# A change to a kernel

A Trainium2 kernel in raw Bass. Each change is traced through the code before it is run; then its result is given, and at the end why.

## The inputs

From the reference program:

~~~python
D_MODEL = 1024
BATCH = 1
SEQ = 1024
DEPTH = 1
CHUNK = 64
N_MEM = 256
RMS_EPS = 1e-6
NEG_INF = -1e30
D_FF = 2816
ML_HEADS = 4
ML_DV = D_MODEL // 8
ML_DQK = ML_DV // 2
ML_V_W = ML_HEADS * ML_DV
ML_QK_W = ML_HEADS * ML_DQK
CONV_W = 4
SW_QHEADS = 8
SW_KVHEADS = 2
SW_DH = 64
SW_Q_W = SW_QHEADS * SW_DH
SW_KV_W = SW_KVHEADS * SW_DH
WINDOW = 128
WIN_CHUNKS = WINDOW // CHUNK
ROPE_THETA = 500000.0
ROT_DIM = SW_DH // 4
MX_HEADS = 4
MX_DH = 128
MX_W = MX_HEADS * MX_DH
N_BRANCH = 3
IN_SIZES = (ML_QK_W, ML_QK_W, ML_V_W, ML_HEADS, ML_HEADS, ML_V_W,
            SW_Q_W, SW_KV_W, SW_KV_W, MX_W, N_BRANCH * D_MODEL)
IN_TOTAL = int(sum(IN_SIZES))
IN_SPLITS = [int(s) for s in np.cumsum(IN_SIZES)[:-1]]
kernel_name = "hybrid_mlstm_swa_memattn_macaron"
~~~

The reference program's inputs, by name, type and shape:

~~~text
x: float32 [1, 1024, 1024]
mem: float32 [1, 256, 1024]
positions: int32 [1, 1024]
ffn1_norm: float32 [1, 1024]
ffn1_w_in: float32 [1, 1024, 5632]
ffn1_w_out: float32 [1, 2816, 1024]
mix_norm: float32 [1, 1024]
mem_norm: float32 [1, 1024]
w_in: float32 [1, 1024, 5896]
b_gate: float32 [1, 3072]
ml_conv_q: float32 [1, 4, 256]
ml_conv_k: float32 [1, 4, 256]
ml_b_i: float32 [1, 4]
ml_b_f: float32 [1, 4]
ml_out_norm: float32 [1, 512]
sw_q_norm: float32 [1, 64]
sw_k_norm: float32 [1, 64]
sw_sinks: float32 [1, 8]
mx_w_kv: float32 [1, 1024, 1024]
mx_q_norm: float32 [1, 128]
mx_k_norm: float32 [1, 128]
w_br_ml: float32 [1, 512, 1024]
w_br_sw: float32 [1, 512, 1024]
w_br_mx: float32 [1, 512, 1024]
w_out: float32 [1, 1024, 1024]
ffn2_norm: float32 [1, 1024]
ffn2_w_in: float32 [1, 1024, 5632]
ffn2_w_out: float32 [1, 2816, 1024]
~~~

## The kernel

This version passes the check below. Parts that the changes do not touch are left out, as marked.

~~~python
import math
from contextlib import ExitStack
import numpy as np
import concourse.bass as bass
from concourse import mybir
F32 = mybir.dt.float32
F32R = mybir.dt.float32r
I32 = mybir.dt.int32
ALU = mybir.AluOpType
ACT = mybir.ActivationFunctionType
AX = mybir.AxisListType
P = 128
D = 1024
KD = D // P
T = 1024
HT = T // 2
FF = 2816
NF = FF // P
NPAIR = NF // 2
NMEM = 256
NG = 24
# ... lines 22 to 31 left out
B_GATE1 = B_MIX1 + N_MIX1
GATES1 = 12
B_MIX2 = B_GATE1 + GATES1
N_MIX2 = 13
B_GATE2 = B_MIX2 + N_MIX2
B_MERGE = B_GATE2 + NG - GATES1
# ... lines 38 to 40 left out
for _n, _w in (("ffn1", KD), ("mix", KD), ("ffn2", KD), ("mem", KD), ("bgate", NG), ("convq", 8),
               ("convk", 8), ("mlnorm", 4), ("swq", 1), ("swk", 1), ("mxq", 1), ("mxk", 1),
               ("sink", SWH), ("bi", 1), ("bf", 1), ("inv", 1), ("eps", 1)):
    COLS[_n] = (sum(w for _, w in COLS.values()), _w)
NCOL = sum(w for _, w in COLS.values())
C_ID, C_ONE, C_BLK, C_PERM, C_MASK = (P * i for i in range(5))
# ... lines 47 to 53 left out
def build(nc, xT, memT, pos, wts, cols_d, const_d, sel_d, out):
    with ExitStack() as top:
# ... lines 56 to 61 left out
            def sb(name, shape, dt=F32):
                return st.enter_context(nc.sbuf_tensor(name, shape, dt, side=side))
            return st, sb
        gate_scr = nc.dram_tensor("gate_scr", (NG, P, T), F32, kind="Internal").ap()
        x_scr = nc.dram_tensor("x_scr", (P, KD, T), F32, kind="Internal").ap()
        base, sb = era("left")
# ... lines 68 to 74 left out
        def col(name, i=0, p0=0, p1=P):
            c = COLS[name][0] + i
            return cols[p0:p1, c:c + 1]
        ident = cst[:, C_ID:C_ID + P]
        ones = cst[:, C_ONE:C_ONE + P]
# ... lines 80 to 83 left out
        eh, sb = era("left")
        h_hi = sb("h_hi", [P, KD, T], F32R)
        h_lo = sb("h_lo", [P, KD, T], F32R)
        em_, sb = era("left")
        mh_hi = sb("mh_hi", [P, KD, NMEM], F32R)
        mh_lo = sb("mh_lo", [P, KD, NMEM], F32R)
        def ffn_buffers(tag, sb):
            return dict(
                u_hi=sb("u_hi" + tag, [P, 2, T], F32R), u_lo=sb("u_lo" + tag, [P, 2, T], F32R),
                sa=sb("sa" + tag, [P, 2, HT]), uf=sb("uf" + tag, [P, 2, 2, HT]),
                sq=sb("sq" + tag, [P, 4, HT]), hf=sb("hf" + tag, [P, 2, HT]), rs=sb("rs" + tag, [P, 2, HT]))
        e1, sb = era("right")
# ... lines 96 to 99 left out
        ey, sb = era("right")
        y_c = sb("y_c", [P, 4, T])
        y_b = sb("y_b", [P, 4, T])
        m1, sb = era("right")
# ... lines 104 to 119 left out
        gst1 = [sb(f"gst1_{i}", [P, HT]) for i in range(2)]
# ... lines 121 to 128 left out
        m2, sb = era("right")
        y_a = sb("y_a", [P, 4, T])
        m2b, sb = era("right")
# ... lines 132 to 136 left out
        m2d, sb = era("right")
# ... lines 138 to 143 left out
        m2e, sb = era("right")
# ... lines 145 to 155 left out
        wvx = sb("wvx", [P, 4, 2 * P])
        num_sb = sb("num_sb", [P, 4 * P])
        c_st = sb("c_st", [P, MLH, 2 * P])
        gst2 = [sb(f"gst2_{i}", [P, HT]) for i in range(2)]
        m2e.close()
        m2b.close()
        eh.close()
# ... lines 163 to 170 stand in the diff
        gt = {g: sb(f"gt_{g}", [P, T]) for g in ("c0", "b0", "a0", "a1", "c1", "b1")}
        mg_hi = sb("mg_hi", [P, 2, T], F32R)
        mg_lo = sb("mg_lo", [P, 2, T], F32R)
        mg = sb("mg", [P, 2, T])
        mtmp = sb("mtmp", [P, HT])
        eg.close()
        eyh.close()
        e2, sb = era("left")
# ... lines 179 to 183 left out
        bank = [top.enter_context(nc.psum_tensor(f"bank{i}", [P, HT], F32)) for i in range(4)]
        wide = [top.enter_context(nc.psum_tensor(f"wide{i}", [P, 2 * HT], F32)) for i in range(2)]
        bank += [wide[i // 2][:, (i % 2) * HT:(i % 2 + 1) * HT] for i in range(4)]
        bank = [b if i >= 4 else b[:, :] for i, b in enumerate(bank)]
# ... lines 188 to 194 left out
        gate_stored = [sem(f"gate_stored{i}") for i in range(2)]
# ... lines 196 to 202 left out
        u_hi_ready, u_ready, o_full, x_added = sem("u_hi_ready"), sem("u_ready"), sem("o_full"), sem("x_added")
        block = top.enter_context(nc.Block())
        def half(t):
            return slice(t * HT, (t + 1) * HT)
        PAIRS = {"ffn1": 0, "merge": NPAIR, "ffn2": NPAIR + 4}
        BY_FEATURE = [(k, t) for k in range(KD) for t in range(2)]
        BY_HALF = [(k, t) for t in range(2) for k in range(KD)]
        NORM_ORDER = [BY_FEATURE, BY_HALF, BY_HALF]
        norm_bank = [bank[3], bank[4]]
        def out_signal(order, n, pair, o):
            last0 = max(i for i, (k, _) in enumerate(order) if k < KD // 2)
            if o in (last0, 15):
                return block_done, n + (2 if o == 15 else 1)
            return o_full, pair * 14 + (o + 1 - (o > last0))
# ... lines 217 to 228 left out
        def done(j):
            return j + 2
# ... lines 231 to 249 left out
        ml_small, row_init = sem("ml_small"), sem("row_init")
        y_split, yh_ready, m_full, m_prod, gated = (sem(n) for n in ("y_split", "yh_ready", "m_full", "m_prod", "gated"))
        waited = sem("waited")
        def apart(eng):
            eng.sem_inc(waited, 1)
        STEP = 4
# ... lines 256 to 266 stand in the diff
                act.wait_ge(gate_full, g + 1)
            else:
                act.wait_ge(block_done, n + 1)
            act.wait_ge(gate_stored[t], g * 16 + 16)
            apart(act)
            act.activation(gst[t][:, :], bank[t], ACT.Tanh, bias=cols[:, bass.ds(g + COLS["bgate"][0], 1)],
                           scale=0.5).then_inc(gate_done, 1)
            act.wait_ge(gate_done, g * 2 + (t + 3))
            act.dma_start(gate_scr[bass.ds(g, 1), :, half(t)].rearrange("a p n -> p (a n)"), gst[t][:, :]
                          ).then_inc(gate_stored[t], 16)
# ... lines 277 to 290 left out
        def mix1_pe(pe, feature_group, first_blocks):
            def stats(s):
                pe.wait_ge(psq_ready, s + 1)
                rhs, c, w = (ones[:, 0:1], s, 1) if s < 4 else (blk2, 4 + 2 * (s - 6), 2)
# ... lines 295 to 298 left out
            def both_halves(stationary, src, done_sem):
                for t in range(2):
                    mm = pe.matmul(w1[:, half(t)], stationary, src[:, half(t)], start=True, stop=True)
                mm.then_inc(done_sem, 1)
            for f in range(N_MIX1):
                n = B_MIX1 + f
                if f == 0:
                    first_blocks(1, n, bank, (p_full, p_full), h_hi, h_lo)
                elif 4 <= f < 12:
# ... lines 308 to 311 left out
                    mm = feature_group(bank[mix1_bank(f, 0) % 4][:, 0:NMEM], n % 2, mh_hi, mh_lo, slice(0, NMEM))
                    mm.then_inc(block_done, 1)
                elif f > 1:
                    pe.wait_ge(split_ready, n + 1)
                    for t in range(2):
# ... lines 317 to 319 left out
                        mm = feature_group(bank[mix1_bank(f, t) % 4], n % 2, h_hi, h_lo, half(t))
# ... lines 321 to 323 left out
                if f == 9:
                    pe.wait_ge(psq_ready, 5)
                    both_halves(ones, sqs[0], c_sum)
# ... lines 327 to 349 left out
            with pe.Fori(0, NT // STEP) as i:
                for u in range(STEP):
# ... lines 352 to 364 left out
                    gate_group(pe, feature_group, *gate_at(B_GATE1, 0, i, u, 0))
# ... lines 366 to 380 left out
                                               kv_st[64 * g:64 * g + 64, 0, 64 * w:64 * w + P], start=u != 0, stop=u != 0 or (c == 3 and w == 1),
                                               skip_group_check=True)
                    mm.then_inc(s2_done, 1)
                    gate_group(pe, feature_group, *gate_at(B_GATE1, 0, i, u, 1))
                    pe.wait_ge(mx_p_ready, done(j))
                    for h in range(MXH):
# ... lines 387 to 392 stand in the diff
                    mm.then_inc(sw_turned, 1)
                    pe.wait_ge(mx_pt, done(j))
                    pe.wait_ge(v_win_ready, done(j))
                    for h in range(MXH):
                        for kk in range(2):
# ... lines 398 to 404 stand in the diff
                        for w in range(2):
                            mm = pe.matmul(b3[64 * g:64 * g + 64, :, 64 * w:64 * w + 64], v_win[:, w, 64 * g:64 * g + 64],
                                           pt_sw[:, 4 * g:4 * g + 4, 64 * w:64 * w + 64], start=True, stop=True)
                    mm.then_inc(sw_out, 1)
        def mix1_act(act):
            act.wait_ge(x_saved, 16)
            act.wait_ge(h_ready, 32)
            act.dma_start(pos_i, pos).then_inc(pos_in, 16)
            def square(s, src, copied, used):
# ... lines 414 to 416 left out
                act.activation(sqs[s % 2], src, ACT.Square).then_inc(psq_ready, 1)
# ... lines 418 to 424 left out
            act.activation(pt_mxf, w1, ACT.Sqrt, bias=col("eps"), scale=1.0 / P).then_inc(c_rms, 1)
# ... lines 426 to 430 left out
            act.activation(pt_mxf, w1, ACT.Sqrt, bias=col("eps"), scale=1.0 / 64).then_inc(k_rms, 1)
# ... lines 432 to 435 left out
            act.activation(rq[:, :, 0:4], st[:, :, 0:4], ACT.Sqrt, bias=col("eps"), scale=1.0 / P).then_inc(rq_rms, 1)
            act.activation(rq[:, :, 4:12], st[:, :, 4:12], ACT.Sqrt, bias=col("eps"), scale=1.0 / 64).then_inc(rq_rms, 1)
# ... lines 438 to 441 left out
            for t in range(2):
                act.sem_inc(gate_stored[t], 16)
            with act.Fori(0, NT // STEP) as i:
                for u in range(STEP):
# ... lines 446 to 454 left out
                    gate_tanh(act, *gate_at(B_GATE1, 0, i, u, 0), gst1)
# ... lines 456 to 458 left out
                    for h in range(SWH):
                        c = 4 + 2 * (h % 4) + h // 4
                        ins = act.activation(p_sw[:, h, :], w1[:, h * P:(h + 1) * P], ACT.Exp, bias=nb_sw[:, h:h + 1],
                                             scale=rq_st[:, c:c + 1], accum_out=sum_sw[:, h:h + 1])
                    ins.then_inc(sw_exp, 1)
                    gate_tanh(act, *gate_at(B_GATE1, 0, i, u, 1), gst1)
# ... lines 465 to 477 stand in the diff
        def mix1_dve(dve):
            step = [0]
            def chain(ins):
                ins.then_inc(own, 1)
                step[0] += 1
                dve.wait_ge(own, step[0])
            def evac(f):
                halves = range(1 if 4 <= f < 12 else 2)
                for t in halves:
                    dst = (y_c[:, f, half(t)] if f < 4 else ck[:, f - 4, :] if f < 8 else p_mx[:, f - 8, :] if f < 12
                           else y_b[:, f - 13, half(t)] if 13 <= f < 17
                           else kv_all[:, f // 17, 64 + t * HT:64 + (t + 1) * HT])
                    dve.wait_ge(*mix1_full(f, t))
                    src = bank[mix1_bank(f, t) % 4]
                    dve.tensor_copy(dst, src if len(halves) == 2 else src[:, 0:NMEM]).then_inc(p_free, 1)
            def angles(table, turn, count):
                chain(dve.tensor_scalar(pt_mxf, p_mxf, 1.0 / (2 * math.pi), turn, ALU.mult, ALU.add))
                chain(dve.tensor_scalar(pt_mxf, pt_mxf, ROUND, ROUND, ALU.add, ALU.subtract))
                src = p_mxf
                for part in (PI2_A, PI2_B, PI2_C):
                    chain(dve.scalar_tensor_tensor(table[:, :], pt_mxf, -part, src, ALU.mult, ALU.add))
                    src = table[:, :]
# ... lines 500 to 507 left out
            chain(dve.tensor_scalar(gains[:, 0:1], col("swq"), 64 ** -0.5, None, ALU.mult))
            chain(dve.scalar_tensor_tensor(gains[:, 1:2], col("mxq"), float(P) ** -0.5, col("mxk"), ALU.mult, ALU.mult))
# ... lines 510 to 513 left out
            chain(dve.tensor_scalar(p_mxf, rope_c[:, :], col("inv"), None, ALU.mult))
# ... lines 515 to 522 left out
            dve.scalar_tensor_tensor(ckf, ckf, gains[:, 1:2], pt_mxf, ALU.mult, ALU.mult).then_inc(ck_ready, 1)
# ... lines 524 to 528 left out
            dve.scalar_tensor_tensor(k_raw, k_raw, col("swk"), pt_mxf, ALU.mult, ALU.mult).then_inc(k_norm, 1)
# ... lines 530 to 534 left out
            chain(dve.tensor_tensor(pt_mxf, w1, rope_s[:, :], ALU.mult))
            chain(dve.tensor_tensor(k_raw, k_raw, rope_c[:, :], ALU.mult))
# ... lines 537 to 547 left out
            with dve.Fori(0, NT // STEP) as i:
                for u in range(STEP):
# ... lines 550 to 553 left out
                    dve.tensor_scalar(q_sw[:, :, :], tile_of(y_b, j), gains[:, 0:1], None, ALU.mult).then_inc(q_sw_ready, 1)
# ... lines 555 to 562 left out
                    dve.scalar_tensor_tensor(nb_mx[:, :], m_mx[:, :], -1.0, rq_st[:, 0:4], ALU.mult, ALU.mult).then_inc(mx_bias, 1)
                    dve.tensor_tensor(q_tmp[:, :, :], bank[3].rearrange("p (a b) -> p a b", a=4),
                                      rope_s[:, bass.ds(j * P, P)].unsqueeze(1).broadcast_to([P, 4, P]), ALU.mult).then_inc(rope_t, 1)
                    dve.wait_ge(q_sw_ready, done(j))
                    dve.tensor_tensor(q_rot[:, :, :], q_sw[:, :, :],
                                      rope_c[:, bass.ds(j * P, P)].unsqueeze(1).broadcast_to([P, 4, P]), ALU.mult).then_inc(rope_x, 1)
# ... lines 569 to 574 left out
                    dve.tensor_tensor(p_mx[:, :, :], p_mx[:, :, :], ri_mx[:, :].unsqueeze(2).broadcast_to([P, MXH, NMEM]),
                                      ALU.mult).then_inc(mx_p_ready, 1)
# ... lines 577 to 581 left out
                    dve.tensor_tensor(m_sw[:, :].rearrange("p (g i) -> p g i", g=2), m_sw[:, :].rearrange("p (g i) -> p g i", g=2),
                                      rqt, ALU.mult).then_inc(sw_small, 1)
# ... lines 584 to 587 left out
                    dve.tensor_scalar(nb_sw[:, :], m_sw[:, :], -1.0, None, ALU.mult).then_inc(sw_small, 1)
# ... lines 589 to 594 left out
                    dve.tensor_tensor(p_sw[:, :, :], p_sw[:, :, :], ri_sw[:, :].unsqueeze(2).broadcast_to([P, SWH, P]),
                                      ALU.mult).then_inc(sw_p_ready, 1)
        cw_turned, cwt_ready = sem("cw_turned"), sem("cwt_ready")
        o_free, conv_step, ml_silu, q_scaled, zi_ready, zabs, row_ln, row_step, row_arg, row_exp, y_a_gain = (sem(n) for n in (
            "o_free", "conv_step", "ml_silu", "q_scaled", "zi_ready", "zabs", "row_ln", "row_step", "row_arg", "row_exp",
            "y_a_gain"))
        (ml_staged, v_staged, b_rows, b_kqv, qd_ready, e_arg, e_exp, e_masked, sc_ready, em_copied, kv_tok, wv_done,
         numden, c_upd, num_copied, den_abs, num_sq, c_new, dn_ready, d2_ready, ms_done, t_ready, t_ok, t_root,
         t_inv, y_norm, y_a_done) = [lsem(n) for n in (
            "ml_staged", "v_staged", "b_rows", "b_kqv", "qd_ready", "e_arg", "e_exp", "e_masked", "sc_ready", "em_copied",
            "kv_tok", "wv_done", "numden", "c_upd", "num_copied", "den_abs", "num_sq", "c_new", "dn_ready", "d2_ready",
            "ms_done", "t_ready", "t_ok", "t_root", "t_inv", "y_norm", "y_a_done")]
        dabs = wvx[:, 0:2, :].rearrange("p a b -> p (a b)")
        sqn = wvx[:, 2:4, :].rearrange("p a b -> p (a b)")
# ... lines 609 to 611 left out
        def mix2_pe(pe, feature_group):
            pe.wait_ge(gate_done, 2 + 2 * GATES1)
            pe.wait_ge(y_b_done, done(NT - 1))
            for f in range(N_MIX2):
                n = B_MIX2 + f
                pe.wait_ge(split_ready, n + 1)
                for t in range(2):
                    q = 2 * f + t
                    if f >= 11:
                        pe.wait_ge(o_free, 2 * (f - 11) + t + 1)
                    else:
                        pe.wait_ge(p_free, 28 + q - 3 if q >= 4 else 28)
                    mm = feature_group(bank[q % 4], n % 2, h_hi, h_lo, half(t))
# ... lines 625 to 630 left out
            pe.wait_ge(o_free, 8)
            pe.wait_ge(sel_in, 16)
            for s in (b_rows, b_kqv, numden, c_upd, ms_done):
                pe.sem_inc(s, 1)
            with pe.Fori(0, NT // STEP) as i:
                for u in range(STEP):
# ... lines 637 to 659 left out
                    gate_group(pe, feature_group, *gate_at(B_GATE2, GATES1, i, u, 0))
# ... lines 661 to 663 left out
                    pe.matmul(bank[7], ones, ml_e[:, :, :].rearrange("p a b -> p (a b)"), start=True, stop=False, skip_group_check=True)
# ... lines 665 to 668 left out
                        pe.matmul(bank[2][:, h * P:(h + 1) * P], vs[:, h, :], ml_e[:, h, :], start=True, stop=False)
                        mm = pe.matmul(bank[2][:, h * P:(h + 1) * P], c_st[:, h, 0:P], qd[:, h // 2, :],
                                       start=False, stop=True)
                    mm.then_inc(numden, 1)
                    pe.wait_ge(wv_done, done(j))
                    for h in range(MLH):
                        r = 64 * (h % 2)
# ... lines 676 to 684 stand in the diff
                act.wait_ge(gate_stored[t], 16 * (GATES1 + 1))
            act.wait_ge(y_b_done, done(NT - 1))
            for f in range(4):
                act.wait_ge(conv_step, 4 * (f + 1))
                act.activation((ml_q if f < 2 else ml_k)[:, f % 2, :], cacc[:, :], ACT.Silu).then_inc(ml_silu, 1)
            act.wait_ge(zi_ready, 4)
# ... lines 691 to 695 left out
            act.activation(lrow, lrow, ACT.Ln, bias=ones[0:4, 0:1]).then_inc(row_ln, 1)
# ... lines 697 to 703 left out
            for f in range(9, 13):
                for t in range(2):
# ... lines 706 to 709 left out
                    act.activation(y_a[:, f - 9, half(t)], bank[(2 * f + t) % 4], ACT.Sigmoid).then_inc(o_free, 1)
            for s in (v_staged, e_exp, em_copied, kv_tok, num_copied, den_abs, num_sq, d2_ready, t_root):
# ... lines 712 to 715 left out
            with act.Fori(0, NT // STEP) as i:
                for u in range(STEP):
# ... lines 718 to 733 left out
                    gate_tanh(act, *gate_at(B_GATE2, GATES1, i, u, 0), gst2)
                    if u:
                        root(j - 1)
                        act.wait_ge(y_a_done, prev(j))
                    act.wait_ge(numden, done(j))
                    act.activation(num_sb[:, :], bank[2], ACT.Copy).then_inc(num_copied, 1)
                    act.wait_ge(c_upd, done(j))
# ... lines 741 to 751 stand in the diff
                dve.wait_ge(gate_stored[t], 16 * (GATES1 + 1))
            dve.wait_ge(y_b_done, done(NT - 1))
            inits = [(cpad[0][:, 0:3], 0.0), (cpad[1][:, 0:3], 0.0), (rows[:, :], 0.0), (cw[:, :], 0.0),
                     (reset[:, :], 1.0), (mst[:, :], 0.0)]
            for k, (where, value) in enumerate(inits):
                dve.memset(where, value).then_inc(row_init, 1)
# ... lines 758 to 764 left out
            for f in range(4):
# ... lines 766 to 772 left out
                for s, tap in enumerate((3, 2, 1, 0)):
                    w = col("convq" if f < 2 else "convk", 4 * (f % 2) + tap)
                    if s == 0:
                        dve.tensor_scalar(cacc[:, :], pad[:, tap:tap + T], w, None, ALU.mult).then_inc(conv_step, 1)
                    else:
                        dve.wait_ge(conv_step, 4 * f + s)
                        dve.scalar_tensor_tensor(cacc[:, :], pad[:, tap:tap + T], w, cacc[:, :], ALU.mult, ALU.add
                                                 ).then_inc(conv_step, 1)
            dve.wait_ge(ml_silu, 2)
            dve.tensor_scalar(ml_q[:, :, :], ml_q[:, :, :], 64 ** -0.5, None, ALU.mult).then_inc(q_scaled, 1)
            for t in range(2):
# ... lines 784 to 786 left out
                dve.tensor_scalar(zrow[:, half(t)], b[32:36, :], col("bf", 0, 32, 36), None, ALU.add).then_inc(zi_ready, 1)
                dve.tensor_scalar(irow[:, half(t)], b[0:4, :], col("bi", 0, 0, 4), None, ALU.add).then_inc(zi_ready, 1)
# ... lines 789 to 794 left out
            dve.tensor_tensor_scan(lrow, reset[:, :], zrow, 0.0, ALU.mult, ALU.add).then_inc(row_step, 1)
# ... lines 796 to 800 left out
            dve.tensor_copy(mst[:, 1:NT].unsqueeze(2), by_chunk(mrow)[:, 0:NT - 1, P - 1:P]).then_inc(row_step, 1)
            dve.wait_ge(row_step, 6)
            r_c, c_c = by_chunk(rows[0:4, :]), by_chunk(cw[0:4, :])
            dve.tensor_tensor(by_chunk(zrow), r_c, mst[:, :].unsqueeze(2).broadcast_to([4, NT, P]), ALU.add).then_inc(row_arg, 1)
            dve.tensor_tensor(by_chunk(irow), c_c, r_c[:, :, P - 1:P].broadcast_to([4, NT, P]), ALU.add).then_inc(row_arg, 1)
            for f in range(5, 9):
# ... lines 807 to 816 stand in the diff
            turned = bank[4][:, 0:36 * NT].rearrange("p (c r) -> p c r", r=36)
            for k in range(2):
                dve.tensor_copy(cwt[:, :, 4 * k:4 * k + 4], turned[:, :, 32 * k:32 * k + 4]).then_inc(cwt_ready, 1)
# ... lines 820 to 825 stand in the diff
                dve.sem_inc(s, 1)
            def finish(j):
                dve.wait_ge(t_root, done(j))
                dve.reciprocal(t_sb[:, :], t_sb[:, :]).then_inc(t_inv, 1)
                dve.wait_ge(t_inv, done(j))
                dve.tensor_tensor(num_sb[:, :], num_sb[:, :], t_sb[:, :], ALU.mult).then_inc(y_norm, 1)
                dve.wait_ge(y_norm, done(j))
                dve.tensor_tensor(tile_of(y_a, j), tile_of(y_a, j), by_chunk(num_sb[:, :]), ALU.mult).then_inc(y_a_done, 1)
            with dve.Fori(0, NT // STEP) as i:
                for u in range(STEP):
# ... lines 836 to 847 left out
                    dve.tensor_tensor(qd[:, :, :], tile_of(ml_q, j), by_chunk(bank[4][:, 0:2 * P]), ALU.mult).then_inc(qd_ready, 1)
# ... lines 849 to 853 left out
                    dve.tensor_tensor(ml_e[:, :, :], ml_e[:, :, :], mask.unsqueeze(1).broadcast_to([P, MLH, P]), ALU.mult
# ... lines 855 to 857 left out
                    dve.tensor_tensor(ml_e[:, :, :], ml_e[:, :, :], by_chunk(bank[5]), ALU.mult).then_inc(sc_ready, 1)
                    dve.wait_ge(kv_tok, done(j))
                    dve.tensor_tensor(wvx[:, :, 0:P], vs[:, :, :], cw_st[:, 4:8].unsqueeze(2).broadcast_to([P, MLH, P]), ALU.mult)
# ... lines 861 to 864 left out
                    for h in range(MLH):
                        r, pr = 64 * (h % 2), h // 2
                        ins = dve.scalar_tensor_tensor(c_st[r:r + 64, h, :], c_st[r:r + 64, h, :], dec[r:r + 64, pr:pr + 1],
                                                       bank[5][r:r + 64, pr * 2 * P:(pr + 1) * 2 * P], ALU.mult, ALU.add)
# ... lines 869 to 871 left out
                    dve.wait_ge(ms_done, done(j))
                    dve.wait_ge(d2_ready, done(j))
                    dve.scalar_tensor_tensor(t_sb[:, :], bank[6], 1.0 / P, em_sb[:, :], ALU.mult, ALU.add).then_inc(t_ready, 1)
# ... lines 875 to 878 left out
        ys = {"c": y_c, "b": y_b, "a": y_a}
# ... lines 880 to 884 left out
        def merge_pe(pe, passes, project_out, project_last):
            def products(p, b):
                n = merge_block(p, b)
                pe.wait_ge(split_ready, n + 1)
                for i, (branch, _) in enumerate(MERGE[b]):
                    for t in range(2):
# ... lines 891 to 894 left out
                        for k in range(4):
                            if p == 0 and t == 0:
                                pe.wait_ge(y_split, 4 * "cba".index(branch) + k + 1)
                            mm = passes(bank[g], n % 2, (4 * i + k) * P, yh[branch][:, k, half(t)], yl[branch][:, k, half(t)],
                                        k == 0, k == 3)
                        mm.then_inc(block_done if g == 3 else m_full, 1)
            pe.wait_ge(gate_done, 2 * NG + 2)
            pe.wait_ge(t_ready, done(NT - 1))
            for p in range(4):
                products(p, 0)
                products(p, 1)
                if p:
                    project_out(PAIRS["merge"] + p - 1, merge_out(p - 1), merge_out(p - 1) % 2, mg_hi, mg_lo)
                products(p, 2)
# ... lines 909 to 918 stand in the diff
            act.wait_ge(y_split, 12)
            for p in range(4):
                for m in range(2):
                    for t in range(2):
                        act.wait_ge(gated, 12 * p + (5 + t if m == 0 else 11 + t))
                        if p and m == 0 and t == 0:
                            act.wait_ge(block_done, merge_out(p - 1) + 2)
# ... lines 926 to 940 stand in the diff
                    for t in range(2):
                        if 2 * i + t == 3:
                            dve.wait_ge(block_done, n + 1)
                        else:
                            dve.wait_ge(m_full, 9 * p + 3 * b + 2 * i + t + 1)
                        if t == 0:
                            dve.wait_ge(gt_in[branch + str(m)], 16 * (p + 1))
                        first = (branch, m) in (("c", 0), ("a", 1))
                        dst = mg[:, m, half(t)] if first else mtmp[:, :]
                        count = 12 * p + 4 * b + 2 * i + t + 1
                        if count > 1:
                            dve.wait_ge(gated, count - 1)
                        ins = dve.scalar_tensor_tensor(dst, g[:, half(t)], 1.0, bank[2 * i + t], ALU.add, ALU.mult)
                        if first:
                            ins.then_inc(gated, 1)
                        else:
                            ins.then_inc(m_prod, 1)
# ... lines 958 to 963 stand in the diff
                gate(p, 1)
                if p:
                    add_out(PAIRS["merge"] + p - 1, merge_out(p - 1), x2)
# ... lines 967 to 974 stand in the diff
                sp.wait_ge(split_ready, n - 1)
                sp.dma_start(raw[slot][:, :], wts[bass.ds(n, 1)].rearrange("a p n -> p (a n)")
                             ).then_inc(raw_loaded[slot], 16)
            def load_gate(g, m, uses):
                if uses:
                    sp.wait_ge(gated, uses)
# ... lines 981 to 999 left out
            for k in range(20):
# ... lines 1001 to 1011 left out
                if k == 1:
                    sp.wait_ge(block_done, B_MERGE)
                    sp.wait_ge(x_saved, 16)
                    for i in range(2):
                        sp.wait_ge(gate_stored[i], 16 * (NG + 1))
# ... lines 1017 to 1030 left out
            for k in range(KD):
                sp.wait_ge(x_added, 16 * (PAIRS["ffn2"] + NPAIR) + 2 * k + 2)
# ... lines 1033 to 1035 left out
        def _(pool):
            def split(n, turn, slot):
                if not (isinstance(n, int) and n < 2):
                    pool.wait_ge(block_done, n - 1)
                pool.wait_ge(raw_loaded[slot], turn * 16 + 16)
                apart(pool)
                pool.tensor_scalar(whi[slot][:, :], raw[slot][:, :], 1.0, 0.0, ALU.mult, ALU.add).then_inc(w_hi_ready, 1)
                pool.wait_ge(w_hi_ready, n + 1)
                pool.tensor_tensor(wlo[slot][:, :], raw[slot][:, :], whi[slot][:, :],
# ... lines 1045 to 1047 left out
            split(0, 0, 0)
            split(1, 0, 1)
            def splits(first, end):
                if first % 2:
                    split(first, first // 2, 1)
                with pool.Fori((first + 1) // 2, end // 2) as i:
                    split(i * 2, i, 0)
                    split(i * 2 + 1, i, 1)
                if end % 2:
                    split(end - 1, end // 2, 0)
            def norm_splits(i, n):
                split(n, n // 2, n % 2)
                for o in range(9, 14):
                    add_square(pool, i, o)
                split(n + 1, (n + 1) // 2, (n + 1) % 2)
# ... lines 1063 to 1070 left out
        def _(pe):
            def passes(dst, slot, wcol, r_hi, r_lo, first, last):
                w_h, w_l = whi[slot][:, wcol:wcol + P], wlo[slot][:, wcol:wcol + P]
# ... lines 1074 to 1076 left out
            def feature_group(dst, slot, hi, lo, cols_of, k_wait=None, before={}):
                for k in range(KD):
                    if k in before:
                        before[k]()
                    if k_wait is not None:
                        pe.wait_ge(h_ready, k_wait + k + 1)
                    mm = passes(dst, slot, k * P, hi[:, k, cols_of], lo[:, k, cols_of], k == 0, k == KD - 1)
                return mm
            def norm_sum(i, t):
                f = (f1, f1, f2)[i]
                pe.wait_ge(sq_used, square_slot(i, KD - 1, t) + 1)
                for c in range(4):
                    mm = pe.matmul(norm_bank[t][:, c:c + 1], f["rs"][:, t, c * P:(c + 1) * P], ones[:, 0:1], start=True, stop=True)
                mm.then_inc(sum_ready, 1)
            def norm_spread(i, t):
                f = (f1, f1, f2)[i]
                pe.wait_ge(diag_ready, 2 * i + t + 1)
                pe.matmul(norm_bank[t], ones, f["uf"][:, 0, t, :], start=True, stop=True).then_inc(rs_ready, 1)
            def ffn_tile(r, tile, n, slot_a, hi, lo):
                for which, full, free in ((0, a_full, a_free), (1, b_full, b_free)):
                    slot = (slot_a + which) % 2
                    pe.wait_ge(split_ready, n + which + 1)
                    for t in range(2):
                        pe.wait_ge(free, 44 * r + tile * 2 + t - 1)
                        mm = feature_group(bank[2 * which + t], slot, hi, lo, half(t))
                        mm.then_inc(block_done if t else full, 1)
            def first_blocks(i, n, banks, full, hi, lo):
                for t in range(2):
                    for w in range(2):
                        before = {}
                        if t == 0:
                            pe.wait_ge(split_ready, n + w + 1)
                            if w:
                                before = {4: lambda: norm_spread(i, 1)}
                            elif i:
                                before = {7: lambda: norm_sum(i, 1)}
# ... lines 1113 to 1121 stand in the diff
                        pe.wait_ge(split_ready, n + b + 1)
                        seen = b
                    pe.wait_ge(x_added, pair * 16 + (o + 13))
                    for c in range(2):
                        mm = passes(bank[4 + o % 4], slot, (2 * m + c) * P, hi[:, c, half(t)], lo[:, c, half(t)], c == 0, c == 1)
                    mm.then_inc(out_signal(order, n, pair, o)[0], 1)
                    if o in between:
                        between[o]()
            def project_last(pair, n, slot0, hi, lo, i):
                project_out(pair, n, slot0, hi, lo, BY_HALF, {9: lambda: norm_sum(i, 0), 11: lambda: norm_spread(i, 0)})
            def ffn(r, f, hi, lo, b0, pairs, i):
# ... lines 1133 to 1136 left out
                if r == 0:
                    pe.wait_ge(mem_acc, 1)
                    pe.matmul(bank[4][:, 0:NMEM], ones, f["rs"][:, 0, 0:NMEM], start=True, stop=True).then_inc(mem_sum, 1)
                ffn_tile(r, 1, b0 + 2, s0, hi, lo)
                with pe.Fori(1, NPAIR) as c:
                    n = c * 6 + (b0 - 2)
                    ffn_tile(r, c * 2, n, s0, hi, lo)
                    project_out(c + (pairs - 1), n + 2, s0, f["u_hi"], f["u_lo"])
                    ffn_tile(r, c * 2 + 1, n + 4, s0, hi, lo)
                if r == 0:
                    project_last(pairs + NPAIR - 1, b0 + 6 * NPAIR - 2, s0, f["u_hi"], f["u_lo"], 1)
                else:
                    project_out(pairs + NPAIR - 1, b0 + 6 * NPAIR - 2, s0, f["u_hi"], f["u_lo"])
# ... lines 1150 to 1153 left out
            ffn(0, f1, h_hi, h_lo, B_FFN1, PAIRS["ffn1"], 0)
            mix1_pe(pe, feature_group, first_blocks)
            mix2_pe(pe, feature_group)
            merge_pe(pe, passes, project_out, project_last)
            ffn(1, f2, h2_hi, h2_lo, B_FFN2, PAIRS["ffn2"], 2)
        @block.scalar
        def _(act):
            def norm(i, x, f, hi):
                order = NORM_ORDER[i]
                def squares(first, end):
                    for o in range(first, end):
                        k, t = order[o]
                        if i == 0 and t == 0:
                            act.wait_ge(x_in[k // 2], 16)
                        if i:
                            act.wait_ge(x_added, 16 * (PAIRS["ffn1"] + NPAIR if i == 1 else PAIRS["ffn2"]) + 1 + o)
# ... lines 1170 to 1176 left out
                        act.activation(dst, x[:, k, half(t)], ACT.Square).then_inc(sq_ready, 1)
                def root(t):
                    act.wait_ge(sum_ready, 2 * i + t + 1)
                    act.activation(norm_s[:, t, :], norm_bank[t][:, 0:4], ACT.Sqrt, bias=col("eps"), scale=1.0 / D).then_inc(rms_ready, 1)
                def round_h(t, first=0, end=KD):
                    for k in range(first, end):
                        act.wait_ge(hf_ready, 16 * i + 8 * t + k + 1)
                        act.activation(hi[:, k, half(t)], f["hf"][:, k % 2, :], ACT.Copy).then_inc(h_hi_ready, 1)
# ... lines 1185 to 1200 left out
            def ffn(r, f, b0, pairs):
# ... lines 1202 to 1209 left out
                def round_u(tile, which, t):
                    act.wait_ge(b_free, tile * 2 + (44 * r + t + 1))
                    act.activation(f["u_hi"][:, which, half(t)], f["uf"][:, which, t, :], ACT.Copy).then_inc(u_hi_ready, 1)
                for tile in range(2):
                    for t in range(2):
                        silu(tile, b0 + 2 * tile, t)
                    if r == 0 and tile == 0:
                        act.wait_ge(mem_sum, 1)
                        act.activation(f["rs"][:, 1, 0:NMEM], bank[4][:, 0:NMEM], ACT.Sqrt, bias=col("eps"), scale=1.0 / D
# ... lines 1219 to 1236 left out
            norm(0, x1, f1, h_hi)
# ... lines 1238 to 1240 left out
            ffn(0, f1, B_FFN1, PAIRS["ffn1"])
            norm(1, x1, f1, h_hi)
# ... lines 1243 to 1246 left out
            ffn(1, f2, B_FFN2, PAIRS["ffn2"])
        @block.vector
        def _(dve):
            def norm(i, x, f, hi, lo, gain, outs=None):
                order = NORM_ORDER[i]
                def diagonal(t):
# ... lines 1253 to 1255 left out
                    dve.tensor_tensor(f["uf"][:, 0, t, :].rearrange("p (c n) -> p c n", c=4), ident.unsqueeze(1).broadcast_to([P, 4, P]),
                                      norm_s[:, t, :].unsqueeze(2).broadcast_to([P, 4, P]), ALU.mult).then_inc(diag_ready, 1)
                def scale(t, k):
# ... lines 1259 to 1263 left out
                    dve.scalar_tensor_tensor(f["hf"][:, k % 2, :], x[:, k, half(t)], col(gain, k), norm_bank[t],
                                             ALU.mult, ALU.mult).then_inc(hf_ready, 1)
                def split_h(t, k):
                    n = 16 * i + 8 * t + k
                    dve.wait_ge(h_hi_ready, n + 1)
                    dve.tensor_tensor(lo[:, k, half(t)], f["hf"][:, k % 2, :], hi[:, k, half(t)], ALU.subtract).then_inc(h_ready, 1)
# ... lines 1270 to 1298 left out
                    if k:
                        split_h(1, k - 1)
            def add_out(pair, n, x, first=0, end=16, order=BY_FEATURE):
                for o in range(first, end):
                    k, t = order[o]
                    dve.wait_ge(*out_signal(order, n, pair, o))
# ... lines 1305 to 1318 stand in the diff
                            dve.wait_ge(block_done, n + 2)
                        dve.wait_ge(a_free, tile * 2 + (44 * r + t + 1))
                        dve.tensor_tensor(f["uf"][:, which, t, :], f["sa"][:, t, :], bank[2 + t], ALU.mult).then_inc(b_free, 1)
                rstd = f["rs"][:, 1, 0:NMEM]
                if r == 0:
                    dve.wait_ge(mem_sq, 1)
                    dve.tensor_reduce(f["rs"][:, 0, 0:NMEM], f["sq"][:, :, :].rearrange("p a b -> p (a b)").rearrange("p (k n) -> p n k", k=KD),
                                      AX.X, ALU.add).then_inc(mem_acc, 1)
                for tile in range(2):
                    product(tile, tile, b0 + 2 * tile)
                    if r == 0 and tile == 0:
# ... lines 1330 to 1332 left out
                        for k in range(KD):
                            dve.scalar_tensor_tensor(memx[:, k, :], memx[:, k, :], col("mem", k), rstd, ALU.mult, ALU.mult
                                                     ).then_inc(mem_h, 1)
                    split_u(pairs, tile, f["uf"], f["u_hi"], f["u_lo"])
                if r == 0:
                    dve.wait_ge(mem_hi, 1)
                    dve.tensor_tensor(mh_lo[:, :, :], memx[:, :, :], mh_hi[:, :, :], ALU.subtract).then_inc(mem_ready, 1)
                with dve.Fori(1, NPAIR) as c:
                    n = c * 6 + (b0 - 2)
# ... lines 1342 to 1349 stand in the diff
            norm(0, x1, f1, h_hi, h_lo, "ffn1")
            ffn(0, x1, f1, B_FFN1, PAIRS["ffn1"])
            def last_outs(pair, n, x):
                return lambda first, end: add_out(pair, n, x, first, end, BY_HALF)
            norm(1, x1, f1, h_hi, h_lo, "mix", last_outs(PAIRS["ffn1"] + NPAIR - 1, B_MIX1 - 2, x1))
            mix1_dve(dve)
            mix2_dve(dve)
            merge_dve(dve, add_out, split_u)
            norm(2, x2, f2, h2_hi, h2_lo, "ffn2", last_outs(PAIRS["merge"] + 3, merge_out(3), x2))
            ffn(1, x2, f2, B_FFN2, PAIRS["ffn2"])
            add_out(PAIRS["ffn2"] + NPAIR - 1, NB - 2, x2)
# ... lines 1361 to 1377 left out
def weight_stream(w):
# ... lines 1379 to 1381 left out
    def outs(m, pair):
        v = m[2 * pair * P:(2 * pair + 2) * P].reshape(2, P, 2, 4, P)
# ... lines 1384 to 1392 left out
    order = [h for i in range(4) for h in (i, i + 4)]
    sq = sq.reshape(D, SWH, 64)[:, order].reshape(D, 512)
    br_sw = w["w_br_sw"].reshape(SWH, 64, D)[order].reshape(512, D)
    pre = np.zeros((D, P), np.float32)
    pre[:, 0:4], pre[:, 32:36] = mi, mf
    gate = [feature(gates, g) for g in range(NG)]
# ... lines 1399 to 1401 left out
    blocks += gate[:GATES1]
    blocks += [feature(mq, i) for i in range(2)] + [feature(mk, i) for i in range(2)] + [feature(pre)]
    blocks += [feature(mv, i) for i in range(4)] + [feature(mo, i) for i in range(4)]
    blocks += gate[GATES1:]
# ... lines 1406 to 1417 left out
def columns(v):
# ... lines 1419 to 1421 left out
    for name, key in (("ffn1", "ffn1_norm"), ("mix", "mix_norm"), ("ffn2", "ffn2_norm"), ("mem", "mem_norm"),
                      ("bgate", "b_gate"), ("mlnorm", "ml_out_norm"), ("mxq", "mx_q_norm"), ("mxk", "mx_k_norm")):
# ... lines 1424 to 1431 left out
    half = 8
    inv = np.float32(500000.0) ** (-np.arange(half, dtype=np.float32) * np.float32(2.0 / 16))
# ... lines 1434 to 1460 left out
~~~

## The check

Each version is built for the chip and then run in the instruction-level simulator with its race detector on. The run must end, and the outputs must be finite and agree with the reference within bounds. A version can fail by a data race, a semaphore race, a deadlock, NaN or inf, wrong values, a read of memory that it has not written, or a refusal by the build. The simulator fills memory that was never written with NaN and refuses most reads of bytes that still belong to an earlier tile.

## Change 1, to the kernel above

~~~diff
--- before.py
+++ after.py
@@ -163,8 +163,9 @@
         ex, sb = era("left")
         x2 = sb("x2", [P, KD, T])
         eyh, sb = era("left")
-        yh = {b: sb(f"yh_{b}", [P, 4, T], F32R) for b in "cba"}
-        yl = {b: sb(f"yl_{b}", [P, 4, T], F32R) for b in "cba"}
+        yh, yl = {}, {}
+        for b in "cba":
+            yh[b], yl[b] = (sb(f"y{x}_{b}", [P, 4, T], F32R) for x in "hl")
         m2.close()
         ey.close()
         eg, sb = era("right")
@@ -256,11 +257,11 @@
         def gate_at(block0, gate0, i, u, k):
             b, t = divmod(3 * u + k, 2)
             return i * 6 + (block0 + b), (block0 + b) % 2, i * 6 + (gate0 + b), t
-        def gate_group(pe, feature_group, n, slot, g, t):
+        def gate_group(pe, feature_group, n, slot, g, t, before={}):
             if t == 0:
                 pe.wait_ge(split_ready, n + 1)
             pe.wait_ge(gate_done, g * 2 + (t + 1))
-            mm = feature_group(bank[t], slot, h_hi, h_lo, half(t))
+            mm = feature_group(bank[t], slot, h_hi, h_lo, half(t), None, before)
             mm.then_inc(block_done if t else gate_full, 1)
         def gate_tanh(act, n, _, g, t, gst):
             if t == 0:
@@ -387,6 +388,7 @@
                         for kk in range(2):
                             mm = pe.transpose(w0[:, (2 * h + kk) * P:(2 * h + kk + 1) * P], p_mx[:, h, kk * P:(kk + 1) * P], ident)
                     mm.then_inc(mx_turned, 1)
+                    gate_group(pe, feature_group, *gate_at(B_GATE1, 0, i, u, 2))
                     pe.wait_ge(sw_p_ready, done(j))
                     for h in range(SWH):
                         mm = pe.transpose(w1[:, h * P:(h + 1) * P], p_sw[:, h, :], ident)
@@ -398,7 +400,6 @@
                             mm = pe.matmul(bank[2][:, h * P:(h + 1) * P], cv[:, kk, h * P:(h + 1) * P], pt_mx[:, 2 * h + kk, :],
                                            start=kk == 0, stop=kk == 1)
                     mm.then_inc(mx_out, 1)
-                    gate_group(pe, feature_group, *gate_at(B_GATE1, 0, i, u, 2))
                     pe.wait_ge(sw_pt, done(j))
                     b3 = bank[3].rearrange("p (i c) -> p i c", i=4)
                     for g in range(2):
@@ -465,13 +466,13 @@
                     act.wait_ge(mx_turned, done(j))
                     act.wait_ge(mx_out, prev(j))
                     act.activation(pt_mxf, w0, ACT.Copy).then_inc(mx_pt, 1)
+                    gate_tanh(act, *gate_at(B_GATE1, 0, i, u, 2), gst1)
                     act.wait_ge(sw_turned, done(j))
                     act.wait_ge(sw_out, prev(j))
                     act.activation(sqs[1], w1, ACT.Copy).then_inc(sw_pt, 1)
                     act.wait_ge(mx_out, done(j))
                     apart(act)
                     act.activation(tile_of(y_c, j), bank[2].rearrange("p (a b) -> p a b", a=4), ACT.Copy).then_inc(y_c_done, 1)
-                    gate_tanh(act, *gate_at(B_GATE1, 0, i, u, 2), gst1)
                     act.wait_ge(sw_out, done(j))
                     apart(act)
                     act.activation(tile_of(y_b, j), bank[3].rearrange("p (a b) -> p a b", a=4), ACT.Copy).then_inc(y_b_done, 1)
@@ -676,9 +677,10 @@
                         mm = pe.matmul(bank[5][r:r + 64, (h // 2) * 2 * P:(h // 2 + 1) * 2 * P], ktok[:, h, :],
                                        wvx[:, h, :], start=True, stop=True)
                     mm.then_inc(c_upd, 1)
-                    gate_group(pe, feature_group, *gate_at(B_GATE2, GATES1, i, u, 1))
-                    pe.wait_ge(num_sq, done(j))
-                    pe.matmul(bank[6], ones, sqn, start=True, stop=True).then_inc(ms_done, 1)
+                    def mean_square():
+                        pe.wait_ge(num_sq, done(j))
+                        pe.matmul(bank[6], ones, sqn, start=True, stop=True).then_inc(ms_done, 1)
+                    gate_group(pe, feature_group, *gate_at(B_GATE2, GATES1, i, u, 1), {2: mean_square})
                     gate_group(pe, feature_group, *gate_at(B_GATE2, GATES1, i, u, 2))
         def mix2_act(act):
             for t in range(2):
@@ -741,11 +743,11 @@
                     act.wait_ge(num_copied, done(j))
                     act.activation(sqn, num_sb[:, :], ACT.Square).then_inc(num_sq, 1)
                     act.activation(dabs, bank[7], ACT.Abs).then_inc(den_abs, 1)
-                    gate_tanh(act, *gate_at(B_GATE2, GATES1, i, u, 1), gst2)
                     act.wait_ge(dn_ready, done(j))
                     act.activation(em_sb[:, :], em_sb[:, :], ACT.Square, scale=EPS ** 0.5).then_inc(d2_ready, 1)
                     if u == STEP - 1:
                         root(j)
+                    gate_tanh(act, *gate_at(B_GATE2, GATES1, i, u, 1), gst2)
                     gate_tanh(act, *gate_at(B_GATE2, GATES1, i, u, 2), gst2)
         def mix2_dve(dve):
             for t in range(2):
@@ -807,10 +809,6 @@
                 for t in range(2):
                     wait_full(f, t)
                     dve.tensor_copy(ml_v[:, f - 5, half(t)], bank[(2 * f + t) % 4]).then_inc(p_free, 1)
-            for i in range(4):
-                dve.wait_ge(o_free, 2 * i + 2)
-                dve.tensor_scalar(y_a[:, i, :], y_a[:, i, :], col("mlnorm", i), None, ALU.mult).then_inc(y_a_gain, 1)
-            dve.wait_ge(y_a_gain, 4)
             dve.wait_ge(row_exp, 3)
             dve.wait_ge(q_scaled, 1)
             dve.wait_ge(cw_turned, 1)
@@ -820,6 +818,10 @@
             dve.wait_ge(cwt_ready, 2)
             dve.memset(c_st[:, :, :], 0.0).then_inc(row_init, 1)
             dve.memset(ks[:, :, :], 0.0).then_inc(row_init, 1)
+            for i in range(4):
+                dve.wait_ge(o_free, 2 * i + 2)
+                dve.tensor_scalar(y_a[:, i, :], y_a[:, i, :], col("mlnorm", i), None, ALU.mult).then_inc(y_a_gain, 1)
+            dve.wait_ge(y_a_gain, 4)
             dve.wait_ge(row_init, len(inits) + 3)
             for s in (ml_staged, qd_ready, e_arg, e_masked, sc_ready, wv_done, c_new, dn_ready, t_ready, t_ok, t_inv,
                       y_norm, y_a_done):
@@ -909,10 +911,10 @@
             project_last(PAIRS["merge"] + 3, merge_out(3), merge_out(3) % 2, mg_hi, mg_lo, 2)
         def merge_act(act):
             act.wait_ge(block_done, B_MERGE)
-            for t in range(2):
-                act.wait_ge(gate_stored[t], 16 * (NG + 1))
             for b in "cba":
-                if b == "a":
+                if b == "b":
+                    for t in range(2):
+                        act.wait_ge(gate_stored[t], 16 * (NG + 1))
                     act.wait_ge(y_a_done, done(NT - 1))
                 for k in range(4):
                     act.activation(yh[b][:, k, :], ys[b][:, k, :], ACT.Copy).then_inc(yh_ready, 1)
@@ -926,15 +928,16 @@
                         act.activation(mg_hi[:, m, half(t)], mg[:, m, half(t)], ACT.Copy).then_inc(u_hi_ready, 1)
         def merge_dve(dve, add_out, split_u):
             dve.wait_ge(block_done, B_MERGE)
-            for t in range(2):
-                dve.wait_ge(gate_stored[t], 16 * (NG + 1))
             dve.wait_ge(y_a_done, done(NT - 1))
             for b in "cba":
+                if b == "b":
+                    for t in range(2):
+                        dve.wait_ge(gate_stored[t], 16 * (NG + 1))
                 for k in range(4):
                     dve.wait_ge(yh_ready, 4 * "cba".index(b) + k + 1)
                     dve.tensor_tensor(yl[b][:, k, :], ys[b][:, k, :], yh[b][:, k, :], ALU.subtract).then_inc(y_split, 1)
             dve.wait_ge(y_split, 12)
-            def gate(p, b):
+            def gate(p, b, split=False):
                 n = merge_block(p, b)
                 for i, (branch, m) in enumerate(MERGE[b]):
                     g = gt[branch + str(m)]
@@ -958,6 +961,8 @@
                             m_count[0] += 1
                             dve.wait_ge(m_prod, m_count[0])
                             dve.tensor_tensor(mg[:, m, half(t)], mg[:, m, half(t)], mtmp[:, :], ALU.add).then_inc(gated, 1)
+                            if split:
+                                split_u(PAIRS["merge"] + p, 1, mg, mg_hi, mg_lo, (t,))
             m_count = [0]
             for p in range(4):
                 gate(p, 0)
@@ -967,8 +972,7 @@
                 else:
                     dve.wait_ge(x_back, 16 * 4)
                 split_u(PAIRS["merge"] + p, 0, mg, mg_hi, mg_lo)
-                gate(p, 2)
-                split_u(PAIRS["merge"] + p, 1, mg, mg_hi, mg_lo)
+                gate(p, 2, split=True)
         @block.sync
         def _(sp):
             def load(n, slot):
@@ -1113,9 +1117,11 @@
                         mm = feature_group(banks[2 * w + t], (n + w) % 2, hi, lo, half(t), 16 * i + 8 * t if w == 0 else None, before)
                         mm.then_inc(block_done if t else full[w], 1)
             def project_out(pair, n, slot0, hi, lo, order=BY_FEATURE, between={}):
-                pe.wait_ge(u_ready, pair * 4 + 4)
+                pe.wait_ge(u_ready, pair * 4 + 3)
                 seen = -1
                 for o, (k, t) in enumerate(order):
+                    if t and not order[o - 1][1] and k == 0:
+                        pe.wait_ge(u_ready, pair * 4 + 4)
                     b, m = divmod(k, 4)
                     slot = (slot0 + b) % 2
                     if b > seen:
@@ -1305,14 +1311,14 @@
                     dve.wait_ge(x_added, pair * 16 + (o + 1))
                     xs = x[:, k, half(t)]
                     dve.scalar_tensor_tensor(xs, bank[4 + o % 4], 0.5, xs, ALU.mult, ALU.add).then_inc(x_added, 1)
-            def split_u(pair, which, src, f_hi, f_lo):
-                for t in range(2):
+            def split_u(pair, which, src, f_hi, f_lo, halves=range(2)):
+                for t in halves:
                     dve.wait_ge(u_hi_ready, pair * 4 + (2 * which + t + 1))
                     dve.tensor_tensor(f_lo[:, which, half(t)], src[:, which, t, :] if len(src.shape) == 4 else src[:, which, half(t)],
                                       f_hi[:, which, half(t)], ALU.subtract).then_inc(u_ready, 1)
             def ffn(r, x, f, b0, pairs):
-                def product(tile, which, n):
-                    for t in range(2):
+                def product(tile, which, n, halves=range(2)):
+                    for t in halves:
                         if t == 0:
                             dve.wait_ge(b_full, tile + (22 * r + 1))
                         else:
@@ -1342,8 +1348,9 @@
                     product(c * 2, 0, n)
                     add_out(c + (pairs - 1), n + 2, x)
                     split_u(c + pairs, 0, f["uf"], f["u_hi"], f["u_lo"])
-                    product(c * 2 + 1, 1, n + 4)
-                    split_u(c + pairs, 1, f["uf"], f["u_hi"], f["u_lo"])
+                    for t in range(2):
+                        product(c * 2 + 1, 1, n + 4, (t,))
+                        split_u(c + pairs, 1, f["uf"], f["u_hi"], f["u_lo"], (t,))
             dve.wait_ge(cols_in, 16)
             bgate = cols[:, COLS["bgate"][0]:COLS["bgate"][0] + NG]
             dve.tensor_scalar(bgate, bgate, 0.5, None, ALU.mult).then_inc(consts_ready, 1)
~~~

### Trace

**Step 1. The hunks in order.**
1. yh/yl are allocated as yh_c, yl_c, yh_b, yl_b, yh_a, yl_a. All are [P,4,T] F32R, on the left.
2. `gate_group` gains `before` and passes it to `feature_group`.
3. Mix1 PE: gate group k=2 moves ahead of the `sw_p_ready` wait (banks 0/1).
4. Mix1 ACT: tanh k=2 moves ahead of the `sw_turned` wait.
5. Mix2 PE: the bank 6 mean-square matmul runs inside gate group k=1, before feature 2.
6. Mix2 ACT: tanh k=1 moves after d2 and `root`.
7. Mix2 DVE: the y_a gain moves after the c_st and ks memsets.
8. Merge ACT and DVE: the `gate_stored` waits (and ACT's `y_a_done`) move to branch "b".
9. Merge DVE: `gate` gains `split`, calling `split_u(..., 1, ..., (t,))` inside itself. The trailing which=1 call goes.
10. `project_out` waits for u_ready +3, then +4 at the first t=1 output.
11. `split_u` and `product` take halves, and the ffn loop alternates them.

**Step 2. Allocation and merge waits.** h_hi and h_lo take 32 KiB each. After `eh.close()`, x2 (32 KiB) covers h_hi, and yh_c plus yl_c (16 KiB each) cover h_lo. Can they be written before `gate_stored`? The last readers of h_lo are the gate matmuls, and both engines first execute `wait_ge(block_done, B_MERGE)`. The last gate half raises that count, and the Trainium skill's TensorE page says MATMULs complete in program order. Branches b and a reach further, over possible mix2 buffers, and are written after `gate_stored` and `y_a_done`. The generator yields two tensors for two names, so no name is missing. The total size is unchanged. This closes on `block_done, B_MERGE`.

**Step 3. Gate group k=2 in mix1.** At i=0, u=0, k=2: divmod(2,2) gives b=1, t=0, so q=2g+t is 2 beyond the k=0 group. It waits for gate_done ≥ q+1, which tanh q−2 supplies (ACT's own wait after tanh q is q+3). That tanh is k=0 of the same tile, earlier on ACT. At u=3, k=2: divmod(11,2) gives (5,1), again with k=0 two back.
New PE order: mx_turned, gate 2, sw_turned, mx_out, sw_out. New ACT order: mx_pt, tanh 2, sw_turned wait, sw_pt, mx_out wait. Each ACT wait is met by PE work whose own needs are earlier in ACT's list, so no cycle appears. Other possible users of banks 0/1 in lines 352 to 380 are left out.

**Step 4. Mean square.** `feature_group(dst, slot, hi, lo, cols_of, k_wait, before)` receives None and the dict in the right positions. The call is made while tracing, so `j` is current. The matmul writes bank 6 while the open group is in bank 0 or 1, so its `start=True` clears has_written bits in another bank only.
Could PE stall on num_sq? ACT makes num_sq after c_upd, which PE has already issued, and before tanh 1. Then ACT waits for dn_ready and, at u=3, in `root(j)`, presumably for the DVE result that needs ms_done. That matmul needs no tanh 1. PE's group-1 gate_done wait is for the previous tile's k=2 tanh (for j=0, mix1's last tanh). Next tile's group 0 needs tanh 1, which follows those. No cycle is seen; the body of `root` is left out.

**Step 5. y_a gain.** The memsets of c_st and ks no longer follow o_free 8, but still follow row_exp 3, cw_turned and cwt_ready 2. The remaining printed ACT work is sigmoids from banks 0 to 3 into y_a, which is in m2, apart from m2e. The gain still precedes the loop through `dve.wait_ge(y_a_gain, 4)`. PE blocks 11 and 12 wait for o_free from ACT, not for the gain. What m2d laid under c_st is left out, so this place closes only as far as it is printed.

**Step 6. project_out.** u_ready counts (0,t0), (0,t1), (1,t0), (1,t1). At +3 everything of t=0 exists. BY_FEATURE hits the condition at o=1. BY_HALF hits it at o=8, since order[7] is (7,0). Every t=1 read follows +4.

**Step 7. ffn halves.** In trip c, product t=0 waits for b_full, then the split waits for u_hi_ready 4·pair+3, which `round_u` gives after b_free for t=0 alone. Product t=1 waits for block_done n+4+2 and a_free. The which=1 part of u_lo is overwritten only after b_full of tile 2c+1, which PE raises behind the previous pair's projection. ACT's loop order is left out; its prologue does both silus of a tile.

**Step 8. Merge split.** Which entries does block 2 hold? The table is in omitted lines, but printed counts fix its shape. `2 * i + t == 3` takes block_done, so each block has two entries. ACT waits for gated 12p+5+t for m=0, so m=0 finishes at block 1, i=0. It waits for 12p+11+t for m=1, so that finishes at block 2, i=1. Six keys are listed as c0, b0, a0, a1, c1, b1, and `first` is c0 or a1. Block 2 is therefore two m=1 entries, neither of them first: c1 and b1.

Run p=0, b=2, i=0, t=0. The wait gated ≥ 8 passes. The product goes to mtmp and raises m_prod; the add raises gated to 9. Then `if split:` stands at the add's level with no test on i, so `split_u(PAIRS["merge"] + 0, 1, mg, mg_hi, mg_lo, (0,))` runs. PAIRS["merge"] is 11, so it waits for u_hi_ready ≥ 44+2+0+1 = 47.

**Step 9. Can 47 be reached?** ffn1 gives 11·4 = 44. ACT's merge m=0 halves give 45 and 46; the split of which=0 consumed those. The 47th is ACT's m=1, t=0 copy, behind `act.wait_ge(gated, 12 * p + (5 + t if m == 0 else 11 + t))`, that is gated ≥ 11. Gated is 9. Counts 10 and 11 come only from DVE adds at i=0, t=1 and i=1, t=0, both later in the same DVE queue. ACT waits for DVE and DVE for ACT. PE then stops too, since its projection of pair 11 needs u_ready 47. No other printed line raises u_hi_ready or gated here, and no schedule avoids it.

**Step 10. Weighing.** The moved groups, early yh_c writes, nested mean square and split waits hold on the printed lines. The split inside `gate` fires after the first of two contributions in block 2, and the cycle is certain in the first merge pass. The earlier residual doubts rest on omitted lines. The forecast is a deadlock between DVE and ACT at gated 9 against 11.

Verdict before the run: it deadlocks (chance of passing: 3 in 100).

### Result

The version deadlocked.

~~~text
DeadlockException: Deadlock detected!
simulate(): machine quiescent with 43 timeline(s) still parked — deadlock:
  core 0 I-151: parked on SemWait { wait: SyncWait { sync_type: semaphore, id: 211, ant_name: Some("gated"), wait_mode: sem_ge_imm, wait_value: Some(10), wait_reg: None }, receive_overhead_ns: 0 }
  core 0 I-4208: parked on SemWait { wait: SyncWait { sync_type: semaphore, id: 211, ant_name: Some("gated"), wait_mode: sem_ge_imm, wait_value: Some(10), wait_reg: None }, receive_overhead_ns: 29 }
~~~

## Trying a fix

Steps 8 and 9 found this. The two printed waits on gated ≥ 10 fit a count stuck at 9; their engines are not shown and the other 41 timelines are cut. `if split:` must act only on the second entry, `i == 1`.

~~~diff
--- before.py
+++ after.py
@@ -962,5 +962,5 @@
                             dve.wait_ge(m_prod, m_count[0])
                             dve.tensor_tensor(mg[:, m, half(t)], mg[:, m, half(t)], mtmp[:, :], ALU.add).then_inc(gated, 1)
-                            if split:
+                            if split and i == 1:
                                 split_u(PAIRS["merge"] + p, 1, mg, mg_hi, mg_lo, (t,))
             m_count = [0]
~~~

The block-2 adds now reach gated 10 before any split. The add at i=1, t=0 gives 11, ACT's copy gives u_hi_ready 47, and the t=0 split follows; 12 and 48 serve t=1. Each pass still makes two which=1 splits, so u_ready totals hold and no space is added. The remaining risk is a fault in later merge passes or ffn2 that the deadlock hid, such as an overlay in omitted lines. A pass is likely. Chance of passing: 90 in 100.

The patched version passed the check.

The pass confirms that moving the split behind the last contribution removes the wait cycle; the patched version was not run on a chip. The one-line patch cures the fault and adds no wait. It gives up no part of the change: at `i == 1` the t=1 accumulation still follows the t=0 split of the finished half. The change's other hunks passed together, so no single one is proven alone.

## Why change 1 failed

A split must stand after every `gated` increment that its `u_hi_ready` count depends on, when those increments come from the same in-order queue. The rule comes from the code. Before the change, the which=1 call stood after `gate(p, 2)` had returned, with all adds issued. The cycle lies in the program's semaphores, and the Trainium skill's hang page names unsatisfiable waits as a cause, so a chip would hang too (not run).

The trace in hindsight. The real cause was reached: steps 8 and 9 decide the case, and their counts recount correctly. Neither printed wait is one of the cycle's own two, `u_hi_ready` ≥ 47 on DVE and `gated` ≥ 11 on ACT; the pass of the one-line patch bears the cycle out. Where step 9 has PE stop is not shown: `products(1, 0)` and `products(1, 1)` stand before the projection of pair 11 in PE's queue, some of their lines (891 to 894) are left out, and one of the printed waits on gated ≥ 10 may be there. The cycle does not depend on it. Steps 2, 3, 4, 5 and 7 rested partly on left-out lines: buffer placement, other users of banks 0 and 1, the body of `root`, what c_st overlays, and ACT's ffn loop. The patched version keeps all those edits and differs only in the test on i, so its pass settles these doubts for the simulator with the edits taken together, not for the chip.

To carry over. When a consumer step is moved inside a loop that accumulates several contributions, compute the count its producer waits for and, if the engine that runs the step also makes those increments, check that it has already issued them at every trip where the step fires.
